# A change to a kernel

A Trainium2 kernel in raw Bass. Each change is traced through the code before it is run; then its result is given, and at the end why.

## The inputs

From the reference program:

~~~python
D_MODEL = 1024
BATCH = 1
SEQ = 256
DEPTH = 2
N_CONV_LAYERS = DEPTH // 2
N_ATTN_LAYERS = DEPTH - N_CONV_LAYERS
N_HEADS = 8
HEAD_DIM = D_MODEL // (2 * N_HEADS)
V_HEAD_DIM = 2 * HEAD_DIM
CONV_WIDTH = 31
FFN_CONV_WIDTH = 3
D_FF = ((8 * D_MODEL // 3 + 255) // 256) * 256
N_BUCKETS = 32
MAX_DISTANCE = 128
MAX_EXACT = N_BUCKETS // 2
Q_BLOCK = 128
EPS = 1e-6
N_MIXERS = 2
CHUNK = 64
RMS_EPS = 1e-6
RWKV_HEAD = 64
RWKV_HEADS = D_MODEL // RWKV_HEAD
DECAY_LORA = max(32, int(round(1.8 * D_MODEL ** 0.5 / 32)) * 32)
A_LORA = max(32, int(round(1.8 * D_MODEL ** 0.5 / 32)) * 32)
GATE_LORA = max(32, int(round(0.6 * D_MODEL ** 0.8 / 32)) * 32)
GN_EPS = 64e-5
N_SHIFT_MIX = 6
SGU_BLOCK = 128
D_SGU = D_MODEL
SGU_GROUPS = 8
SGU_GROUP_DIM = D_SGU // SGU_GROUPS
LN_EPS = 1e-5
D_FF_2 = -(-8 * D_MODEL // (3 * 256)) * 256
N_A = (DEPTH + 1) // N_MIXERS + (0 if N_MIXERS == 2 else 0)
N_B = DEPTH // N_MIXERS
_drawn_inputs = setup_inputs
def setup_inputs(seed=0):
    out = dict(first_inputs(seed))
    for name, value in second_inputs(seed + 1).items():
        if name != "x":
            out[name + "_2"] = value
    return out
def setup_inputs(seed=0):
    import zlib
    import numpy as np
    out = dict(_drawn_inputs(seed))
    spreads = {}
    factors = {'cm_b1': 2.966, 'rwkv_gn_b_2': 3.584, 'sgu_b_in_2': 4.847, 'sgu_ln_b_2': 8.0}
    for name, (base, spread) in spreads.items():
        noise = np.random.default_rng([zlib.crc32(name.encode()), seed]).standard_normal(out[name].shape)
        drawn = base * np.exp(spread * noise) if base else spread * noise
        out[name] = __import__('jax').numpy.asarray(drawn.astype(out[name].dtype))
    for name, factor in factors.items():
        out[name] = (out[name] * factor).astype(out[name].dtype)
    return out
~~~

## The kernel

This version passes the check below. Parts that the changes do not touch are left out, as marked.

~~~python
from contextlib import ExitStack
import math
import numpy as np
import concourse.bass as bass
from concourse import mybir
F32 = mybir.dt.float32
F32R = mybir.dt.float32r
ALU = mybir.AluOpType
ACT = mybir.ActivationFunctionType
AX_X = mybir.AxisListType.X
ds = bass.ds
P = 128
D = 1024
T = 256
DC = D // P
# ... lines 16 to 20 left out
HEADS = 8
HEAD_DIM = 64
# ... lines 23 to 44 left out
START, COUNT, TILES, OWN = {}, {}, {}, {}
# ... lines 46 to 58 left out
BESIDE_AT, FIRST_BESIDE = {}, {}
# ... lines 60 to 68 left out
LATE_MODS, LAST_MODS = FIRST_BESIDE["att_q"], FIRST_BESIDE["att_out"]
# ... lines 70 to 87 left out
COL = {}
# ... lines 89 to 121 left out
def program(nc, w8, w11, wmod, par, con, xin, relb, crow, lora_in, lora_out, sgu_ws, sgu_bs, out):
    scratch = nc.dram_tensor("rel_bias_rows", (HEADS, 384), F32, kind="Internal").ap()
    with ExitStack() as ctx:
        used = {}
        def S(name):
            if name not in used:
                used[name] = ctx.enter_context(nc.semaphore(name))
            return used[name]
# ... lines 130 to 147 left out
        inv = fixed("inv", [P, 2, T])
# ... lines 149 to 154 left out
        small = fixed("small", [P, 32])
# ... lines 156 to 162 left out
        def at(place, name, shape, dt=F32, plus=0):
            return nc.alloc_sbuf_tensor_at(name, shape, dt, offset=arena + (int(place * F) + plus) // 32 * 32)
# ... lines 165 to 167 left out
        OH = at(2, "OH", [P, DC, T], F32R)
        OL = at(3, "OL", [P, DC, T], F32R)
        tmp = at(4, "tmp", [P, 4, 2, T])
        GH = at(5, "GH", [P, FC, T], F32R)
        GL = at(5, "GL", [P, FC, T], F32R, plus=4 * FC * T)
        modraw = at(5, "modraw", [P, SLOTS, D], plus=8 * FC * T)
        cond = at(13, "cond", [P, D])
        modlate, modlast = at(0, "modlate", [P, 2, D]), at(5, "modlast", [P, 2, D])
        def mod_at(m, s):
            if not isinstance(m, int) or m < LATE_MODS:
                return modraw[:, s]
            return (modlate if m < LAST_MODS else modlast)[:, s - SLOTS + 2]
        upad = at(5, "upad", [P, DC, PAD + T])
        cv = at(7, "cv", [P, DC, T])
        diags = at(8, "diags", [P, 2, PE_TAPS, P])
        PH = at(5, "PH", [P, DC, T], F32R)
        PL = at(6, "PL", [P, DC, T], F32R)
        K = at(7, "K", [P, DC, T])
# ... lines 186 to 192 stand in the diff
        aT = at(3, "aT", [P, 2, T], plus=2048)
        O = at(4, "O", [P, HEADS, T])
        H = at(1, "H", [P, DC, T + 1])
        XX = at(0, "XX", [P, DC, T])
        RH2 = at(4, "RH2", [P, DC, T], F32R)
        RL2 = at(5, "RL2", [P, DC, T], F32R)
        xs = at(9, "xs", [P, DC, T]), at(7, "xs_a", [P, DC, T]), at(8, "xs_g", [P, DC, T])
# ... lines 200 to 230 left out
        X64 = (nc.alloc_sbuf_tensor_at("X64a", [P, RH, 2 * BLK], F32, offset=hi_at + half + 4096),
               at(1, "X64b", [P, RH, 2 * BLK], plus=4096))
# ... lines 233 to 243 left out
        wsT = at(8, "wsT", [P, DC, P], plus=4096)
        bsb = at(9, "bsb", [P, DC, P])
        ps01, ps23 = (ctx.enter_context(nc.psum_tensor(n, [P, 1024], F32)) for n in ("ps01", "ps23"))
        PS = [x[:, 512 * n:512 * (n + 1)] for x in (ps01, ps23) for n in range(2)]
# ... lines 248 to 256 left out
        ident, ones, heads_ones = const("ident"), const("ones"), const("heads")
# ... lines 258 to 261 left out
        mod_done = S("mod_done")
        par_landed, con_landed, x_landed = S("par_landed"), S("con_landed"), S("x_landed")
        operand_ready = S("operand_ready")
        ready_at, n = {}, 0
        for name in ("conv_up", "conv_down", "ffn0_up", "att_v", "att_q", "att_out", "ffn1_up", "rw_k", "rw_r",
# ... lines 267 to 280 left out
        def wait(eng, sem, value):
            if isinstance(value, int) and value <= 0:
                return
            eng.wait_ge(sem, value)
        def bodies(eng, name, body, peel_first=False, peel_last=False, peel_all=False):
# ... lines 286 to 317 left out
        def _(sp):
            sp.dma_start(cond[:], crow.to_broadcast([P, D])).then_inc(S("c_landed"), 16)
            def load_mod(m, s):
                wait(sp, mod_done, slot_free(m, s) if isinstance(m, int) else m)
# ... lines 322 to 326 left out
            def load_unit(name, i, r):
                kt = TILES[name]
                src = w8 if kt == KT else w11
                wait(sp, lo_made, START[name] - 3 + r + 4 * i)
# ... lines 331 to 335 left out
            def distance_biases():
                sp.wait_ge(S("bias_rows"), 1)
                sp.dma_start(scratch, xt[0:HEADS].rearrange("p a t -> p (a t)")[:, 0:384]).then_inc(S("rows_stored"), 16)
                sp.wait_ge(S("rows_stored"), 16)
                sp.wait_ge(mod_done, LATE_MODS)
                skewed = bass.AP(tensor=scratch.tensor, offset=0, ap=[[1, P], [384, HEADS], [1, T]])
                sp.dma_start(biasrev[:], skewed).then_inc(S("bias_landed"), 16)
# ... lines 343 to 375 left out
            for name in NAMES:
                if name == "conv_down":
                    sp.dma_start(con_sb[:, EARLY:NCONST], con[:, EARLY:NCONST]).then_inc(S("rest_landed"), 16)
                    sp.dma_start(small[0:32, 16:24], relb).then_inc(S("rest_landed"), 16)
# ... lines 380 to 391 left out
        def _(pe):
            def keep_busy(n, bank, width=T):
                for _ in range(n):
                    pe.matmul(PS[bank][:, 0:width], ones, con_sb[:, 0:width], start=True, stop=True)
            def early_taps(c, q):
                pe.wait_ge(S("diags_made"), c + 1)
                pe.wait_ge(evac_done, 2 * c + 2)
                wait(pe, S("cv_ready"), c - 1)
# ... lines 400 to 407 left out
            def layer(name, oh, ol, between=None, peel_first=False, fresh=False, after_chunk=None, beside=0):
                kt, start = TILES[name], START[name]
                down = kt == KT_DOWN
                def body(i, last):
                    for r in range(SLOTS):
                        u = start + 4 * i + r
                        k0 = kt * (r % 2) if down else 0
                        bank = PS[r - r % 2 if down else r]
                        pe.wait_ge(lo_made, u + 1)
                        if not (fresh and isinstance(i, int) and i == 0):
                            wait(pe, evac_done, u - 3)
                        elif r == 0:
                            pe.wait_ge(evac_done, start)
                        for k in range(kt):
                            if r == 0 or (down and r == 1):
                                pe.wait_ge(S("hidden_split") if down else operand_ready, ready_at[name] + k0 + k + 1)
                            w = slice(k * P, (k + 1) * P)
                            first = k == 0 and (not down or r % 2 == 0)
                            final = k == kt - 1 and (not down or r % 2 == 1)
                            pe.matmul(bank[:, 0:T], lo[:, r, w], oh[:, k0 + k], start=first, stop=False)
                            pe.matmul(bank[:, 0:T], hi[:, r, w], ol[:, k0 + k], start=False, stop=False)
                            ins = pe.matmul(bank[:, 0:T], hi[:, r, w], oh[:, k0 + k], start=False, stop=final)
                            if after_chunk and isinstance(i, int) and i == 0 and r == 0:
                                after_chunk(k)
                            if beside and isinstance(i, int) and i == 0 and r == 0 and k < kt - 1:
                                keep_busy(1, 7, beside)
                        ins.then_inc(mm_done, 1)
                        if between:
                            between(i, r)
                bodies(pe, name, body, peel_first=(start == 0) or peel_first)
            def sum_chunks(ready, base, src, columns, done):
                for c in range(DC):
                    if base and c:
                        keep_busy(1, 7)
# ... lines 442 to 446 left out
            def first_layer(name, n):
# ... lines 448 to 457 left out
                layer(name, OH, OL, between, peel_first=True, fresh=True, after_chunk=after_chunk)
            def out_layer(name, oh, ol, n, then):
# ... lines 460 to 464 left out
                keep_busy(then, 7)
            pe.wait_ge(con_landed, 16)
            norm(0)
            pe.wait_ge(mod_done, 11)
            keep_busy(14, 7)
            layer("conv_up", OH, OL, between_conv_units)
            keep_busy(5, 6)
# ... lines 472 to 476 left out
            keep_busy(2, 0)
# ... lines 478 to 481 left out
            keep_busy(9, 0)
            out_layer("conv_down", OH, OL, 0, 0)
            pe.wait_ge(S("rest_landed"), 32)
            pe.matmul(PS[6][0:HEADS, 0:384], small[0:32, 16:24], con_sb[0:32, CCOL["bucket"]:CCOL["bucket"] + 384],
                      start=True, stop=True).then_inc(S("rows_done"), 1)
            keep_busy(8, 7)
            norm(1)
            keep_busy(8, 7)
            layer("ffn0_up", OH, OL, peel_first=True, beside=P)
            out_layer("ffn0_down", GH, GL, 1, 13)
            first_layer("att_v", 2)
            layer("att_k", OH, OL)
            def transposes(count, src, banks, copied, done):
                for g in range(count):
                    wait(pe, copied, g - len(banks) + 1)
                    for q in range(4):
                        ins = pe.transpose(PS[banks[g % len(banks)]][:, q * P:(q + 1) * P], src(g, q), ident)
# ... lines 499 to 502 left out
            layer("att_q", PH, PL)
            pe.wait_ge(evac_done, START["att_out"])
            pe.wait_ge(S("vt_copied"), 4)
            pe.matmul(PS[5][:, 0:2], ones, small[:, 2:4], start=True, stop=True).then_inc(S("lam_sum"), 1)
            NA = 2 * HEADS
            def scores(n):
                h, qb = n // 2, n % 2
                nk = P * (qb + 1)
                wait(pe, S("att_exp"), 2 * n - 2)
                for c in range(2):
# ... lines 513 to 522 stand in the diff
                    scores(n + 1)
                if 1 <= n <= NA:
                    m = n - 1
                    pe.wait_ge(S("att_probs"), m + 1)
                    if m == 1:
                        pe.wait_ge(S("lam_ready"), 1)
                    wait(pe, S("aT_copied"), m - 1)
                    for kb in range(m % 2 + 1):
                        ins = pe.transpose(PS[4 + m % 2][:, kb * P:(kb + 1) * P], aa[:, m % 2, kb * P:(kb + 1) * P], ident)
                    ins.then_inc(S("aT_done"), 1)
                if n >= 2:
                    m = n - 2
                    pe.wait_ge(S("aT_copied"), m + 1)
                    wait(pe, S("o_copied"), m - 1)
                    for kb in range(m % 2 + 1):
                        ins = pe.matmul(PS[6 + m % 2][:, 0:P], VT[:, kb, (m // 2) * P:(m // 2 + 1) * P],
                                        aT[:, m % 2, kb * P:(kb + 1) * P], start=(kb == 0), stop=(kb == m % 2))
                    ins.then_inc(S("pv_done"), 1)
            for c in range(HEADS):
                pe.wait_ge(S("osq_ready"), c + 1)
                w = CCOL["whole_row"] + 7 - c
                ins = pe.matmul(PS[0][0:HEADS, 0:T], con_sb[:, w:w + HEADS], SQ[:, c], start=(c == 0), stop=(c == HEADS - 1))
            ins.then_inc(S("ostat_done"), 1)
# ... lines 546 to 554 stand in the diff
            layer("ffn1_up", OH, OL, peel_first=True, beside=P)
            out_layer("ffn1_down", GH, GL, 3, 10)
            norm(4)
            keep_busy(20, 7)
            def half_sums(dst, src, c):
                w = CCOL["half_row"] + 14 - 2 * c
                return pe.matmul(dst, con_sb[:, w:w + RH], src, start=(c == 0), stop=(c == DC - 1))
            def spread_halves(dst, head_rows, rows, c):
                return pe.matmul(dst, head_rows[:, c * P:(c + 1) * P], rows, start=True, stop=True)
            def kk_sum(c):
                pe.wait_ge(S("kksq_ready"), c + 1)
                half_sums(PS[4][0:RH, 0:T], (root, inv)[c % 2][:, 0], c).then_inc(S("kk_summed"), 1)
# ... lines 567 to 569 left out
            layer("rw_k", OH, OL, kk_sums, peel_first=True, beside=P)
# ... lines 571 to 587 left out
            for j in range(3 * DC):
                bank = PS[5 + j % 3]
                wait(pe, S("lora2_used"), j - 2)
                if j < 2 * DC:
                    c, b = j // 2, j % 2
                    rows = slice(LORA * b, LORA * (b + 1))
                    pe.wait_ge(S("lora1_used"), b + 1)
                    ins = pe.matmul(bank[:, 0:T], l2[rows, 0, c * P:(c + 1) * P], root[rows, 0], start=True, stop=True)
                else:
# ... lines 597 to 599 left out
                    ins = pe.matmul(bank[:, 0:T], l2[:, 2, c * P:(c + 1) * P], inv[:, 0], start=False, stop=True)
                ins.then_inc(S("lora2_done"), 1)
            def kk_spreads(i, r):
# ... lines 603 to 607 left out
                for c in range(3 * k, min(3 * k + 3, DC)):
                    wait(pe, S("kk_ready"), c - 2)
                    spread_halves(PS[5 + c % 3][:, 0:T], head_rows_k, inv[0:RH, 1], c).then_inc(S("kk_spread"), 1)
            layer("rw_r", RH2, RL2, kk_spreads, peel_first=True)
# ... lines 612 to 636 left out
            for g in range(8):
                wait(pe, S("rwt_copied"), g - 3)
# ... lines 639 to 684 left out
            def z_part(k):
                tb, g = PAIRS[k]
                pe.wait_ge(S("apb_made"), 2 * k + 2)
                wait(pe, S("yc_copied"), k)
# ... lines 689 to 787 left out
            for c in range(DC):
                wait(pe, S("gn_scaled"), c - 2)
                spread_halves(PS[5 + c % 3][:, 0:T], head_rows_y, inv[0:RH, 0], c).then_inc(S("gn_spread"), 1)
# ... lines 791 to 816 left out
            for g in range(DC):
                wait(pe, S("sgu_used"), g - 1)
# ... lines 819 to 825 left out
        def _(act):
            def weights_hi(name, i, r, kt):
# ... lines 828 to 830 left out
                wait(act, mm_done, u - 3)
                act.activation(hi[:, s, 0:kt * P], raw[:, s, 0:kt * P], ACT.Copy).then_inc(hi_made, 1)
            def layer(name, evacuate, peel_first=False, hold=False):
                start, kt, nxt = START[name], TILES[name], next_tiles(name)
                def body(i, last):
                    for r in range(SLOTS):
                        if not (last and r >= LEAD):
                            weights_hi(name, i, r, kt)
                        elif nxt and not hold:
                            weights_hi(name, i, r, nxt)
                        evacuate(i, r, start + 4 * i + r)
                bodies(act, name, body, peel_first=peel_first or start == 0, peel_last=(nxt != kt or start == 0))
            def copy_out(dst, func=ACT.Copy, b=None, scale=1.0):
                def evacuate(i, r, u):
                    act.wait_ge(mm_done, u + 1)
                    c = 4 * i + r
                    o = dst[:].rearrange("p c t -> p (c t)")[:, ds(T * c, T)]
                    if b is None:
                        ins = act.activation(o, PS[r][:, 0:T], func, scale=scale)
                    else:
                        ins = act.activation(o, PS[r][:, 0:T], func, bias=par_sb[:, ds(COL[b[0]] + b[1] + c, 1)])
                    ins.then_inc(evac_done, 1)
                return evacuate
# ... lines 854 to 878 left out
            def take_root(dst, sums, mean, e, summed, count, done):
                act.wait_ge(summed, count)
                act.activation(dst, sums, ACT.Sqrt, scale=mean, bias=e).then_inc(done, 1)
            def scaled_hi(n, gain):
                for c in range(0, DC, 2):
                    wait_x(act, n - 1, c)
                    for k in (c, c + 1):
                        act.activation(OH[:, k], X[:, k], ACT.Copy, scale=gain(k)).then_inc(S("oh_ready"), 1)
# ... lines 887 to 897 left out
            def norm(n, shifts=()):
                if n:
                    x_root(n)
                for dst, shift, base in shifts:
                    for c in range(DC):
# ... lines 903 to 907 left out
                        ins.then_inc(S("oh_ready"), 1)
            pair0 = {n: FC * k for k, n in enumerate(UP)}
            flatpar = par_sb
            def conv_ffn_up(name, l):
                def evacuate(i, r, u):
# ... lines 913 to 917 left out
                    wait(act, S("prod_made"), pair - 1)
                    act.activation(tmp[:, kind, q], PS[r][:, 0:T], ACT.Identity, scale=flatpar[:, ds(w, 1)],
                                   bias=flatpar[:, ds(b, 1)]).then_inc(S("tap2_made"), 1)
# ... lines 921 to 924 left out
                layer(name, evacuate, peel_first=(l == 0))
            def glu_up(name, n):
# ... lines 927 to 935 left out
                layer(name, evacuate, peel_first=True)
# ... lines 937 to 941 left out
            def diagonals(c, q):
                wait(act, S("taps_done"), c - 1)
                for j in range(PE_TAPS):
                    ins = act.activation(diags[:, q, j], ident, ACT.Copy, scale=par_sb[:, ds(COL["cm_dw"] + j * DC + c, 1)])
# ... lines 946 to 948 left out
            for s in range(LEAD):
                act.wait_ge(raw_landed[s], 16)
                act.activation(hi[:, s, 0:KT * P], raw[:, s, 0:KT * P], ACT.Copy).then_inc(hi_made, 1)
            norm(0, [(OH, 0, 0)])
            def conv_up(i, r, u):
                if r % 2:
                    act.wait_ge(mm_done, u + 1)
                    c = 2 * i + r // 2
                    wait(act, evac_done, START["conv_up"] + 4 * i + r - 3)
                    act.activation(tmp[:, 0, r // 2], PS[r][:, 0:T], ACT.Sigmoid,
                                   bias=par_sb[:, ds(COL["cm_b1"] + DC + c, 1)]).then_inc(S("glu_gate"), 1)
# ... lines 960 to 967 left out
            for c in range(DC):
                act.wait_ge(S("cv_scaled"), c + 1)
                act.activation(Y[:, c], cv[:, c], ACT.Silu, bias=col("cm_ln_b", c)).then_inc(S("cv_silu"), 1)
                act.wait_ge(S("cv_silu"), c + 1)
                act.activation(OH[:, c], Y[:, c], ACT.Copy).then_inc(S("oh_ready"), 1)
            layer("conv_down", with_square(0, False, own_gain(0), True))
            residual(0)
            norm(1, [(OH, 24, DC)])
# ... lines 976 to 982 left out
            layer("att_v", values_root, peel_first=True)
            def query_hi(c):
                act.wait_ge(S("ht_ready"), 2 * DC + c + 1)
                act.activation(PH[:, c], HT[:, c], ACT.Identity, bias=mods[:, 48 + c:49 + c]).then_inc(S("oh_ready"), 1)
            def queries_hi(i, r, u):
                if 4 * i + r:
                    query_hi(4 * i + r - 1)
# ... lines 990 to 996 stand in the diff
            for n in range(NA + 2):
                if n < NA:
                    nk, s = P * (n % 2 + 1), n % 2
                    act.wait_ge(S("att_negmax"), n + 1)
                    wait(act, S("att_probs"), n - 1)
                    for c in range(2):
                        act.activation(pr[:, s, c, 0:nk], PS[2 * s + c][:, 0:nk], ACT.Exp, scale=-1.0,
                                       bias=small[:, 8 + 2 * s + c:9 + 2 * s + c],
                                       accum_out=small[:, 12 + 2 * s + c:13 + 2 * s + c]).then_inc(S("att_exp"), 1)
                if 1 <= n <= NA:
                    m = n - 1
                    nk = P * (m % 2 + 1)
                    act.wait_ge(S("aT_done"), m + 1)
                    wait(act, S("pv_done"), m - 1)
                    act.activation(aT[:, m % 2, 0:nk], PS[4 + m % 2][:, 0:nk], ACT.Copy).then_inc(S("aT_copied"), 1)
                if n >= 2:
                    m = n - 2
                    act.wait_ge(S("pv_done"), m + 1)
                    act.activation(O[:, m // 2, (m % 2) * P:(m % 2 + 1) * P], PS[6 + m % 2][:, 0:P], ACT.Copy
                                   ).then_inc(S("o_copied"), 1)
                    if m % 2:
# ... lines 1018 to 1026 stand in the diff
            conv_ffn_up("ffn1_up", 1)
            layer("ffn1_down", with_square(3, True, own_gain(3)))
            residual(3)
            norm(4)
            def mixed_hi(n, dst, chunks):
                for c in chunks:
                    act.wait_ge(S("xt_ready"), DC * n + c + 1)
                    act.activation(dst[:, c], xt[:, c % 4], ACT.Copy).then_inc(S("xh_ready"), 1)
            mixed_hi(0, OH, range(DC))
            def keys_out(i, r, u):
                k = 4 * i + r
                act.wait_ge(mm_done, u + 1)
                wait(act, S("kk_summed"), k - 1)
                act.activation((root, inv)[k % 2][:, 0], PS[r][:, 0:T], ACT.Square, scale=col("k_k", k)
                               ).then_inc(S("kksq_ready"), 1)
                act.activation(K_[:, k], PS[r][:, 0:T], ACT.Copy).then_inc(evac_done, 1)
                if k >= 4:
                    mixed_hi(1, RH2, range(2 * (k - 4), 2 * (k - 4) + 2))
            layer("rw_k", keys_out, peel_first=True)
# ... lines 1046 to 1049 left out
            act.activation(root[LORA:P, 0], PS[1][LORA:P, 0:T], ACT.Copy).then_inc(S("lora1_used"), 1)
            act.preload_act_table(ACT.Sigmoid)
            mixed_hi(2, OH, range(DC))
# ... lines 1053 to 1055 left out
            act.activation(inv[:, 0], PS[3][:, 0:T], ACT.Sigmoid).then_inc(S("lora1_used"), 1)
            for j in range(3 * DC):
                act.wait_ge(S("lora2_done"), j + 1)
                src = PS[5 + j % 3][:, 0:T]
                if j == 2 * DC:
                    act.activation(inv[0:RH, 1], PS[4][0:RH, 0:T], ACT.Sqrt).then_inc(S("kkroot_ready"), 1)
                    act.preload_act_table(ACT.Exp)
                if j >= 2 * DC:
                    ins = act.activation(G_[:, j - 2 * DC], src, ACT.Copy)
                elif j % 2 == 0:
                    ins = act.activation(W_[:, j // 2], src, ACT.Sigmoid, bias=col("w0", j // 2))
                else:
                    ins = act.activation(A_[:, j // 2], src, ACT.Sigmoid, bias=col("a0", j // 2))
                ins.then_inc(S("lora2_used"), 1)
            def decays(i, r, u):
                k = 4 * i + r
                if k < 2:
                    for g in (2 * k, 2 * k + 1):
                        act.wait_ge(S("cum_ready"), g + 1)
                        act.activation(E1[:, 4 * g:4 * g + 4], cum[:, 4 * g:4 * g + 4], ACT.Exp, scale=-KAPPA
                                       ).then_inc(S("e1_ready"), 1)
                        act.wait_ge(S("e1_ready"), g + 1)
                        act.activation(E2[:, 4 * g:4 * g + 4], cum[:, 4 * g:4 * g + 4], ACT.Exp, scale=KAPPA
                                       ).then_inc(S("e2_ready"), 1)
                copy_out(R_)(i, r, u)
                if k in (5, 7):
                    act.wait_ge(S("abt_made"), 2 * (k // 3))
                    for c in range(4 * (k // 7), 4 * (k // 7) + 4):
                        act.activation(A_[:, c], A_[:, c], ACT.Identity, scale=col("k_a", c), bias=mid_ka[:, c:c + 1]
                                       ).then_inc(S("key_scale"), 1)
            layer("rw_r", decays, peel_first=True)
            def flat(x):
                return x.rearrange("p q t -> p (q t)")
            def at_copy(n):
                act.wait_ge(S("at_done"), n + 1)
                act.activation(flat(AT[:, 4 * n:4 * n + 4]), PS[4 + n % 4][:, :], ACT.Copy).then_inc(S("at_copied"), 1)
            for n in range(4):
                at_copy(n)
            def values_out(i, r, u):
# ... lines 1095 to 1097 left out
                if k == 1:
# ... lines 1099 to 1101 left out
                    for b in range(NB):
                        rows = slice(BLK * b, BLK * (b + 1))
                        act.activation(Dg[rows], AT[rows, :, rows], ACT.Copy).then_inc(S("dg_made"), 1)
                copy_out(V_)(i, r, u)
            layer("rw_v", values_out, peel_first=True, hold=True)
            for g in range(8):
                act.wait_ge(S("rwt_done"), g + 1)
                dst = (VR if g < 4 else Btok)[:, (g % 4) // 2, (g % 2) * 512:(g % 2 + 1) * 512]
                act.activation(dst, PS[g % 4][:, :], ACT.Copy).then_inc(S("rwt_copied"), 1)
# ... lines 1111 to 1131 left out
            for k, (tb, g) in enumerate(PAIRS):
                act.wait_ge(S("z_done"), k + 1)
                act.activation(Zs[:].rearrange("p b q i -> p (b q i)"), PS[7][:, :], ACT.Copy).then_inc(S("z_copied"), 1)
                act.wait_ge(S("u_done"), k + 1)
                act.activation(Us[:].rearrange("p b q i -> p (b q i)"), PS[3][:, :], ACT.Copy).then_inc(S("u_copied"), 1)
                act.wait_ge(S("yc_done"), k + 1)
                act.activation(Yc[:, 2 * g:2 * g + 4, tb * P:(tb + 1) * P], PS[7][:, :].rearrange("p (q t) -> p q t", q=4),
                               ACT.Copy).then_inc(S("yc_copied"), 1)
# ... lines 1140 to 1146 left out
            for c in range(DC):
                act.wait_ge(S("yg_ready"), c + 1)
                act.activation(OH[:, c], Yc[:, c], ACT.Copy).then_inc(S("oh_ready"), 1)
# ... lines 1150 to 1168 left out
            def gate_norm(i, r, u):
# ... lines 1170 to 1177 left out
                if k in (5, 6):
                    for c in range(4 * (k - 5), 4 * (k - 5) + 4):
                        act.wait_ge(S("v_scaled"), c + 1)
                        act.activation(Vs_[:, c], Vs_[:, c], ACT.Identity, bias=col("sgu_ln_b", c)).then_inc(S("vn_ready"), 1)
            layer("sgu_u", gate_norm, peel_first=True)
            for g in range(4):
                act.wait_ge(S("vnt_done"), g + 1)
                act.activation(VNT[:, g // 2, 4 * (g % 2):4 * (g % 2) + 4].rearrange("p g c -> p (g c)"),
                               PS[4 + g][:, :], ACT.Copy).then_inc(S("vnt_copied"), 1)
            for c in range(DC):
                act.wait_ge(S("us_ready"), c + 1)
                act.activation(OH[:, c], Us_[:, c], ACT.Copy).then_inc(S("oh_ready"), 1)
# ... lines 1190 to 1196 left out
        def _(dve):
            chain = Chain(dve, S("dve_chain"))
            stt = dve.scalar_tensor_tensor
# ... lines 1200 to 1205 left out
            def mod_unit(m, s, landed):
                dve.wait_ge(mod_landed[s], 16 * landed)
                stt(out=mod_at(m, s), in0=mod_at(m, s), scalar=1.0, in1=cond[:], op0=ALU.mult, op1=ALU.mult,
                    accum_out=mod_sums[:, ds(m, 1)]).then_inc(mod_done, 1)
            def layer(name, evacuate=None, peel_all=False, peel_first=False, hold=False):
                start, kt, nxt = START[name], TILES[name], next_tiles(name)
                def body(i, last):
                    for r in range(SLOTS):
                        if not (last and r >= LEAD):
                            weights_lo(name, i, r, kt)
                        elif nxt and not hold:
                            weights_lo(name, i, r, nxt)
                        if evacuate:
                            evacuate(i, r, start + 4 * i + r)
                        for m, s, landed in riders(name, i, r):
                            mod_unit(m, s, landed)
                if peel_all:
                    for i in range(COUNT[name] // SLOTS):
                        body(i, i == COUNT[name] // SLOTS - 1)
                else:
                    bodies(dve, name, body, peel_first=peel_first, peel_last=(nxt != kt))
# ... lines 1227 to 1229 left out
            def residual(n, next_gain=None):
                invert(inv[:, 0], root[:, 0], S("yroot_ready"), n + 1)
                pairs = DC // 2
                def scale(p):
                    dve.tensor_tensor(Y[:, 2 * p:2 * p + 2], Y[:, 2 * p:2 * p + 2],
                                      inv[:, 0].unsqueeze(1).to_broadcast([P, 2, T]), ALU.mult).then_inc(S("y_scaled"), 1)
# ... lines 1236 to 1255 left out
            oh_count = [0]
            def scaled_lo(c, gain):
                oh_count[0] += 1
                dve.wait_ge(S("oh_ready"), oh_count[0])
                stt(out=OL[:, c], in0=X[:, c], scalar=gain(c), in1=OH[:, c].bitcast(F32), op0=ALU.mult, op1=ALU.subtract
                    ).then_inc(operand_ready, 1)
            def late_inverse(n):
                invert(inv[:, 1], root[:, 1], S("xroot_ready"), n + 1)
            def low_part(src, h, l, c, shift=None):
                oh_count[0] += 1
                dve.wait_ge(S("oh_ready"), oh_count[0])
                if shift is None:
                    ins = dve.tensor_tensor(l[:, c], src[:, c], h[:, c].bitcast(F32), ALU.subtract)
                else:
                    ins = stt(out=l[:, c], in0=src[:, c], scalar=mods[:, shift + c:shift + c + 1],
                              in1=h[:, c].bitcast(F32), op0=ALU.add, op1=ALU.subtract)
                ins.then_inc(operand_ready, 1)
# ... lines 1273 to 1286 left out
            def modulation(first, count, done):
                dve.wait_ge(mod_done, done)
# ... lines 1289 to 1375 left out
            dve.tensor_tensor(xt[0:HEADS].rearrange("p a t -> p (a t)")[:, 0:384], PS[6][0:HEADS, 0:384],
                              con_sb[0:HEADS, CCOL["future"]:CCOL["future"] + 384], ALU.add).then_inc(S("bias_rows"), 1)
            pair0 = {n: FC * k for k, n in enumerate(UP)}
            def product(q, pair, a, b):
                dve.wait_ge(S("silu_made"), pair + 1)
                wait(dve, S("hidden_split"), pair - 1)
                dve.tensor_tensor(tmp[:, 3, q], a, b, ALU.mult).then_inc(S("prod_made"), 1)
            def conv_ffn_up(name, l):
                units0 = 2 * FC * l
                def evacuate(i, r, u):
# ... lines 1386 to 1390 left out
                    stt(out=t[:, 1:], in0=PS[r][:, 0:T - 1], scalar=par_sb[:, ds(w + 2 * FC, 1)], in1=t[:, 1:],
                        op0=ALU.mult, op1=ALU.add).then_inc(S("tap1_made"), 1)
                    dve.wait_ge(S("tap1_made"), unit + 1)
                    stt(out=t[:, 2:], in0=PS[r][:, 0:T - 2], scalar=par_sb[:, ds(w, 1)], in1=t[:, 2:],
# ... lines 1395 to 1398 left out
                layer(name, evacuate, peel_first=(l == 0))
            def glu_up(name, n):
                def evacuate(i, r, u):
# ... lines 1402 to 1408 left out
                    dve.tensor_tensor(tmp[:, 0, q], PS[r - 1][:, 0:T], inv[:, 1], ALU.mult).then_inc(S("gate_scaled"), 1)
                    dve.tensor_tensor(tmp[:, 1, q], PS[r][:, 0:T], inv[:, 1], ALU.mult).then_inc(evac_done, 2)
                    dve.wait_ge(evac_done, u + 1)
                    product(q, pair, tmp[:, 2, q], tmp[:, 1, q])
                layer(name, evacuate, peel_first=True)
# ... lines 1414 to 1423 left out
            def normed_out(dst, k):
                dve.wait_ge(mm_done, START["att_v" if dst is V else "att_k"] + k + 1)
                dve.tensor_tensor(dst[:, k], PS[k % 4][:, 0:T], inv[:, 1], ALU.mult).then_inc(evac_done, 1)
# ... lines 1427 to 1434 left out
            def queries_input(i, r, u):
                c = 4 * i + r
                normed_out(K, c)
                stt(out=HT[:, c], in0=X[:, c], scalar=ngain[:, 2, c:c + 1], in1=inv[:, 1], op0=ALU.mult, op1=ALU.mult
                    ).then_inc(S("ht_ready"), 1)
                if c >= 2:
                    low_part(HT, PH, PL, c - 2, 48)
            layer("att_k", queries_input, peel_all=True)
            for c in (DC - 2, DC - 1):
                low_part(HT, PH, PL, c, 48)
            for g in range(4):
                dve.wait_ge(S("vt_done"), g + 1)
                dve.tensor_copy(VT[:, g // 2, (g % 2) * 512:(g % 2 + 1) * 512], PS[4 + g][:, :]
                                ).then_inc(S("vt_copied"), 1)
# ... lines 1449 to 1455 stand in the diff
            dve.tensor_scalar(small[:, 7:8], small[:, 6:7], -LAMBDA_INIT, None, ALU.add).then_inc(S("lam_ready"), 1)
            dve.wait_ge(S("lam_ready"), 1)
            neg_lam = small[:, 7:8]
            NA = 2 * HEADS
            rs = small[:, 24:28]
            for n in range(NA + 1):
                if n < NA:
                    h, qb, s = n // 2, n % 2, n % 2
                    nk = P * (qb + 1)
                    wait(dve, S("att_exp"), 2 * n - 2)
                    dve.wait_ge(S("att_scores"), n + 1)
                    dve.tensor_reduce(small[:, 8 + 2 * s:10 + 2 * s],
                                      (ps01, ps23)[s][:, :].rearrange("p (c n) -> p c n", c=2)[:, :, 0:nk], AX_X, ALU.min
                                      ).then_inc(S("att_negmax"), 1)
                if n >= 1:
                    m, s = n - 1, (n - 1) % 2
                    nk = P * (s + 1)
                    dve.wait_ge(S("att_exp"), 2 * m + 2)
                    chain.link(dve.reciprocal(rs[:, 2 * s:2 * s + 2], small[:, 12 + 2 * s:14 + 2 * s]))
                    wait(dve, S("aT_done"), m - 1)
                    chain.link(dve.tensor_scalar(aa[:, s, 0:nk], pr[:, s, 1, 0:nk], rs[:, 2 * s + 1:2 * s + 2], neg_lam,
                                                 ALU.mult, ALU.mult))
                    stt(out=aa[:, s, 0:nk], in0=pr[:, s, 0, 0:nk], scalar=rs[:, 2 * s:2 * s + 1], in1=aa[:, s, 0:nk],
                        op0=ALU.mult, op1=ALU.add).then_inc(S("att_probs"), 1)
            chain.link(dve.tensor_scalar(small[:, 0:1], col("subln_g"), 1.0 - LAMBDA_INIT, None, ALU.mult))
            for name in ("att_v", "att_k", "att_q"):
                next_modulation(name)
            gate_gain(2, 5 * DC)
# ... lines 1484 to 1496 stand in the diff
            next_modulation("att_out")
            gate_gain(3, 7 * DC)
            conv_ffn_up("ffn1_up", 1)
            layer("ffn1_down")
            residual(3)
            invert(inv[:, 1], root[:, 1], S("xroot_ready"), 5)
            chain.add(dve.memset(H[:, :, 0:1], 0.0))
            def mixed(dst, j, c, sem):
                stt(out=dst, in0=XX[:, c], scalar=col("mix", DC * j + c), in1=H[:, c, 1:], op0=ALU.mult, op1=ALU.add
                    ).then_inc(sem, 1)
            def mixed_xt(j, n, c):
                wait(dve, operand_ready, ready_at["rw_k"] + DC * n + c - 3)
                mixed(xt[:, c % 4], j, c, S("xt_ready"))
            def mixed_lo(n, h, l, c):
                dve.wait_ge(S("xh_ready"), DC * n + c + 1)
                dve.tensor_tensor(l[:, c], xt[:, c % 4], h[:, c].bitcast(F32), ALU.subtract).then_inc(operand_ready, 1)
            for p in range(DC // 2 + 1):
                c = 2 * p
                if c < DC:
                    for k in (c, c + 1):
                        stt(out=H[:, k, 1:], in0=X[:, k], scalar=col("norm_g2", k), in1=inv[:, 1], op0=ALU.mult, op1=ALU.mult
# ... lines 1518 to 1521 left out
                    dve.tensor_tensor(XX[:, c:c + 2], H[:, c:c + 2, 0:T], H[:, c:c + 2, 1:], ALU.subtract
# ... lines 1523 to 1526 left out
                if p:
                    for k in (c - 2, c - 1):
                        mixed_lo(0, OH, OL, k)
# ... lines 1530 to 1547 left out
            for c in range(DC + 2):
                if c < DC:
                    mixed_xt(2, 2, c)
                if c >= 2:
                    mixed_lo(2, OH, OL, c - 2)
# ... lines 1553 to 1561 left out
            for g in range(4):
                js = slice(4 * g, 4 * g + 4)
                dve.tensor_tensor(cum[:, js], cum[:, js], mid[:, 0, js].unsqueeze(2).to_broadcast([P, 4, P + 1]), ALU.subtract
                                  ).then_inc(S("cum_ready"), 1)
            dve.wait_ge(S("kkroot_ready"), 1)
            chain.link(dve.tensor_scalar(inv[0:RH, 1], inv[0:RH, 1], 1e-12, None, ALU.max))
            dve.reciprocal(inv[0:RH, 1], inv[0:RH, 1]).then_inc(S("kkinv_ready"), 1)
# ... lines 1569 to 1660 left out
            def gram_masks(k, b, p):
                dve.wait_ge(S("gram_done"), 2 * k + b % 2 + 1)
                wait(dve, S("yc_done"), k - 1)
# ... lines 1664 to 1688 left out
            for tb in range(2):
                dve.wait_ge(S("level_done"), tb + 3)
                dve.tensor_copy(TT[2 * BLK:3 * BLK, RH * tb:RH * (tb + 1), 3 * BLK:],
                                blocks_of(PS[2 * tb + 1], slice(2 * BLK, 3 * BLK), BLK)).then_inc(S("level_by_dve"), 1)
            tt_base(2)
            for tb in range(2):
                dve.wait_ge(S("level_done"), tb + 5)
                dve.tensor_copy(X64[tb][RN:P, 8:], blocks_of(PS[2 * tb + 1], slice(RN, P), RN)).then_inc(S("level_by_dve"), 1)
# ... lines 1697 to 1718 left out
            for g in range(4):
                dve.wait_ge(S("gnsum_done"), g + 1)
                y = Yc[:, 2 * g:2 * g + 2].rearrange("p c t -> p (c t)")
                stt(out=y, in0=PS[g][:, :], scalar=-1 / RN, in1=y, op0=ALU.mult, op1=ALU.add).then_inc(S("gn_centred"), 1)
# ... lines 1723 to 1725 left out
            dve.reciprocal(inv[0:RH, 0], root[0:RH, 0]).then_inc(S("gninv_ready"), 1)
# ... lines 1727 to 1741 left out
            def gelu_input(k, start):
                dve.wait_ge(mm_done, start + k + 1)
                dve.wait_ge(evac_done, start + k - 3)
                dve.tensor_tensor(tmp[:, k % 4, 0], PS[k % 4][:, 0:T], inv[:, 1], ALU.mult).then_inc(S("gelu_input"), 1)
# ... lines 1746 to 1774 left out
            for g in range(DC):
                dve.wait_ge(S("spatial_done"), g + 1)
                t = xt[:, g % 2].rearrange("p (n i) -> p n i", n=2)
                dve.tensor_tensor(t, PS[6 + g % 2][:, 0:T].rearrange("p (n i) -> p n i", n=2),
                                  bsb[:, g].unsqueeze(1).to_broadcast([P, 2, P]), ALU.add).then_inc(S("sgu_used"), 1)
# ... lines 1780 to 1790 left out
        def _(pool):
            def add_up(n):
                for c in range(1, DC - 1):
                    pool.wait_ge(S("ysq_ready"), DC * n + c + 1)
                    wait(pool, S("sq_added"), (DC - 2) * n + c - 1)
# ... lines 1796 to 1815 left out
            def make_head_rows(dst):
                pool.tensor_copy(dst.rearrange("p (h i) -> p h i", h=RH),
                                 ident[0:RH, 0:RH].unsqueeze(2).to_broadcast([RH, RH, RN])).then_inc(S("head_rows_made"), 1)
            pool.wait_ge(operand_ready, ready_at["rw_v"] + DC)
# ... lines 1820 to 1909 left out
~~~

## The check

Each version is built for the chip and then run in the instruction-level simulator with its race detector on. The run must end, and the outputs must be finite and agree with the reference within bounds. A version can fail by a data race, a semaphore race, a deadlock, NaN or inf, wrong values, a read of memory that it has not written, or a refusal by the build. The simulator fills memory that was never written with NaN and refuses most reads of bytes that still belong to an earlier tile.

## Change 1, to the kernel above

~~~diff
--- before.py
+++ after.py
@@ -186,7 +186,9 @@
         Q = at(8, "Q", [P, DC, T])
         V = at(9, "V", [P, DC, T])
         VT = at(10, "VT", [P, 2, D])
-        bias = at(11, "bias", [P, HEADS, T])
+        bias_hi = at(11, "bias_hi", [P, HEADS, T], F32R)
+        bias_lo = at(0, "bias_lo", [P, HEADS, T], F32R)
+        ident_r = at(3, "ident_r", [P, P], F32R, plus=4096)
         biasrev = at(12, "biasrev", [P, HEADS, T])
         pr = at(2, "pr", [P, 2, 2, T], plus=4096)
         aa = at(3, "aa", [P, 2, T])
@@ -513,10 +515,11 @@
                     rows = slice(HEAD_DIM * c, HEAD_DIM * (c + 1))
                     pe.matmul(PS[2 * (n % 2) + c][:, 0:nk], Q[rows, h, qb * P:(qb + 1) * P], K[rows, h, 0:nk],
                               start=True, stop=False)
-                for c in range(2):
-                    ins = pe.matmul(PS[2 * (n % 2) + c][:, 0:nk], ident, bias[:, h, T - nk:T], start=False, stop=True)
+                for part, last in ((bias_hi, False), (bias_lo, True)):
+                    for c in range(2):
+                        ins = pe.matmul(PS[2 * (n % 2) + c][:, 0:nk], ident_r[:], part[:, h, T - nk:T], start=False, stop=last)
                 ins.then_inc(S("att_scores"), 1)
-            pe.wait_ge(S("att_scaled"), 1)
+            pe.wait_ge(S("att_scaled"), 3)
             scores(0)
             for n in range(NA + 2):
                 if n + 1 < NA:
@@ -546,9 +549,11 @@
             keep_busy(4, 7)
             pe.wait_ge(S("oinv_ready"), 1)
             for c in range(HEADS):
-                wait(pe, S("o_normed"), c - 2)
-                pe.matmul(PS[1 + c % 3][:, 0:T], ident[0:HEADS, c:c + 1].to_broadcast([HEADS, P]), inv[0:HEADS, 0],
-                          start=True, stop=True).then_inc(S("o_spread"), 1)
+                wait(pe, S("o_normed"), c // 2 - 2)
+                pe.matmul(PS[5 + c // 2 % 3][:, c % 2 * T:(c % 2 + 1) * T], ident[0:HEADS, c:c + 1].to_broadcast([HEADS, P]),
+                          inv[0:HEADS, 0], start=True, stop=True).then_inc(S("o_spread"), 1)
+                if c % 2:
+                    keep_busy(1, 1)
             out_layer("att_out", OH, OL, 2, 10)
             norm(3)
             keep_busy(8, 7)
@@ -990,7 +995,15 @@
             layer("att_k", queries_hi, peel_first=True)
             query_hi(DC - 1)
             act.wait_ge(evac_done, START["att_q"])
-            layer("att_q", copy_out(Q, scale=-HEAD_DIM ** -0.5))
+            queries_out = copy_out(Q, scale=-HEAD_DIM ** -0.5)
+            def queries_and_biases(i, r, u):
+                queries_out(i, r, u)
+                if 4 * i + r == COUNT["att_q"] - 3:
+                    act.activation(ident_r[:], ident, ACT.Copy).then_inc(S("att_scaled"), 1)
+                if 4 * i + r == COUNT["att_q"] - 2:
+                    act.wait_ge(S("bias_landed"), 16)
+                    act.activation(bias_hi[:], biasrev[:, :, ::-1], ACT.Copy, scale=-1.0).then_inc(S("att_scaled"), 1)
+            layer("att_q", queries_and_biases, peel_first=True)
             act.wait_ge(S("lam_sum"), 1)
             act.activation(small[:, 4:6], PS[5][:, 0:2], ACT.Exp).then_inc(S("lam_exp"), 1)
             NA = 2 * HEADS
@@ -1018,9 +1031,9 @@
                         act.wait_ge(S("o_copied"), m + 1)
                         act.activation(SQ[:, m // 2], O[:, m // 2], ACT.Square).then_inc(S("osq_ready"), 1)
             take_root(root[0:HEADS, 0], PS[0][0:HEADS, 0:T], 1 / P, eps[0:HEADS], S("ostat_done"), 1, S("oroot_ready"))
-            for c in range(DC):
-                act.wait_ge(S("o_normed"), c + 1)
-                act.activation(OH[:, c], O[:, c], ACT.Copy).then_inc(S("oh_ready"), 1)
+            for p in range(DC // 2):
+                act.wait_ge(S("o_normed"), p + 1)
+                act.activation(OH[:, 2 * p:2 * p + 2], O[:, 2 * p:2 * p + 2], ACT.Copy).then_inc(S("oh_ready"), 2)
             layer("att_out", with_square(2, False, own_gain(2)))
             residual(2)
             norm(3, [(OH, 48 + 24, 3 * DC)])
@@ -1449,7 +1462,10 @@
             def turn_bias(i, r, u):
                 if 4 * i + r == COUNT["att_q"] - 1:
                     dve.wait_ge(S("bias_landed"), 16)
-                    dve.tensor_scalar(bias[:], biasrev[:, :, ::-1], -1.0, None, ALU.mult).then_inc(S("att_scaled"), 1)
+                    dve.wait_ge(S("att_scaled"), 2)
+                    dve.wait_ge(mod_done, LAST_MODS)
+                    stt(out=bias_lo[:], in0=biasrev[:, :, ::-1], scalar=-1.0, in1=bias_hi[:].bitcast(F32), op0=ALU.mult,
+                        op1=ALU.subtract).then_inc(S("att_scaled"), 1)
             layer("att_q", turn_bias, peel_all=True)
             dve.wait_ge(S("lam_exp"), 1)
             chain.link(dve.tensor_tensor(small[:, 6:7], small[:, 5:6], small[:, 4:5], ALU.subtract))
@@ -1484,13 +1500,18 @@
             scale_gain(3, 6 * DC)
             dve.wait_ge(S("oroot_ready"), 1)
             dve.reciprocal(inv[0:HEADS, 0], root[0:HEADS, 0]).then_inc(S("oinv_ready"), 1)
-            for c in range(DC + 2):
-                if c < DC:
-                    dve.wait_ge(S("o_spread"), c + 1)
-                    stt(out=O[:, c], in0=O[:, c], scalar=small[:, 0:1], in1=PS[1 + c % 3][:, 0:T], op0=ALU.mult, op1=ALU.mult
+            for p in range(DC // 2 + 1):
+                if p < DC // 2:
+                    dve.wait_ge(S("o_spread"), 2 * p + 2)
+                    y = O[:, 2 * p:2 * p + 2].rearrange("p c t -> p (c t)")
+                    stt(out=y, in0=y, scalar=small[:, 0:1], in1=PS[5 + p % 3][:, :], op0=ALU.mult, op1=ALU.mult
                         ).then_inc(S("o_normed"), 1)
-                if c >= 2:
-                    low_part(O, OH, OL, c - 2)
+                if p:
+                    last = slice(2 * p - 2, 2 * p)
+                    oh_count[0] += 2
+                    dve.wait_ge(S("oh_ready"), oh_count[0])
+                    dve.tensor_tensor(OL[:, last], O[:, last], OH[:, last].bitcast(F32), ALU.subtract
+                                      ).then_inc(operand_ready, 2)
             layer("att_out", peel_all=True)
             residual(2)
             norm(3, [(own_gain(ngain, 3), OH, OL, 48 + 24)])
~~~

### Trace

1. The diff, hunk by hunk.
 - Buffers: `bias` becomes `bias_hi` (place 11) and `bias_lo` (place 0). `ident_r` is added at place 3 plus 4096.
 - PE scores: one fp32 identity matmul per c becomes two F32R ones, and `att_scaled` is awaited at 3.
 - PE spreads: chunk pairs go to banks 5, 6, 7, with `keep_busy(1, 1)`.
 - ACT att_q: writes `ident_r` at unit 5 and `bias_hi` at unit 6.
 - ACT after attention: OH by pairs, `oh_ready` +2.
 - DVE `turn_bias`: writes `bias_lo` after `att_scaled` 2 and `mod_done` LAST_MODS.
 - DVE norm: O by pairs, OL by pairs, `operand_ready` +2.

2. Do the new buffers overlap live data? `bias_hi` and `bias_lo` take 8·256·4 = 8192 bytes each, which fits in one place. In place 3, `aa` takes bytes 0-2047, `aT` 2048-4095 and `ident_r` 4096-4607, so those three are disjoint. OL covers all these bytes and is read by att_k's matmuls. The `ident_r` write follows `queries_out` for unit 5, which waits for `mm_done` past all of att_k. TensorE matmuls complete in program order, as the Trainium skill's TensorE page states, so the OL reads are over.

3. Is place 11 free at unit 6? `modraw` begins 8·22·256 = 45056 bytes after place 5, at about place 10.4, and its four 4096-byte slots end at about 12.4. ACT first waits `bias_landed` 16. SP issues that DMA only after `sp.wait_ge(mod_done, LATE_MODS)`, and later mods go to `modlate` or `modlast`. The users of `modraw` are therefore finished through this chain.

4. Is place 0 free for `bias_lo`? `modlate` is [P, 2, D] = 8192 bytes, the same bytes as `bias_lo`. Its users are mods LATE_MODS to LAST_MODS−1. `dve.wait_ge(mod_done, LAST_MODS)` covers their loads and in-place updates, and the next mods land in `modlast`. XX comes after ffn1. The places of SQ, Y and HT are in lines left out; nothing printed puts them at place 0.

5. Can that `mod_done` wait block itself? In the DVE body, `evacuate(...)` runs before `for m, s, landed in riders(name, i, r)`, and `mod_done` is incremented only by DVE. A rider of att_q at i=1, r=3 would stand behind the wait and hang the engine. Riders on units 0 to 6 have already been issued and satisfy it. `riders` and `BESIDE_AT` are left out, so the position of the last att_q mod is not printed. This stays open as the main risk.

6. `att_scaled` values: ACT gives 1 (ident_r, unit 5) and 2 (bias_hi, unit 6). DVE waits 2, then gives 3. PE waits 3. Only ACT can supply the first two, since DVE's increment lies behind its own wait, so no different increment can meet a wait. Each name has its writer before PE's first `scores(0)`.

7. Does `4 * i + r == COUNT["att_q"] - 3` evaluate in Python? COUNT is 8, so the units are i=0 and i=1. With `peel_first=True`, i=0 is peeled and one trip is left. `decays` and `keys_out` test `k in (5, 7)` and `k >= 4` under the same call form with eight units, and these tests need an integer i=1. Units 5 and 6 are therefore reached as integers.

8. Can ACT at unit 6 starve the bias DMA? SP needs `bias_rows`, already given in an earlier layer, and `mod_done` LATE_MODS, given by riders before att_q. DVE can finish att_k without ACT's unit 6. SP's call position is left out; SP weight loads wait for `lo_made` about three units back, and ACT's `weights_hi` for the unit precedes its evacuate. No printed cycle appears.

9. Values: hi = F32R(−rev) and lo = −rev − hi, with both read in the same reversed order. The sum in PSUM restores the old bias to better than a single F32R. `ident_r` holds exact 0 and 1. Flags for bank c: the QK matmul starts, hi has start=False and stop=False, lo has stop=True. No second start falls in that bank. Both matmul operands are F32R and the output is fp32. ACT reads and writes SBUF only. The bias stt has both SBUF inputs on partition 0.

10. Spread banks. c=0,1 go to bank 5, c=2,3 to bank 6, c=4,5 to bank 7, and c=6,7 to bank 5 again. At c=6 the wait is 3−2 = 1, so `o_normed` 1 has freed bank 5. Each pair uses columns 0:256 and 256:512. The second start=True clears bits and not data, per the skill's PSUM page, and neither half accumulates further. DVE waits `o_spread` 2p+2 (2, 4, 6, 8), so it never reads a bank while its second half is written.

11. Earlier readers of banks 5, 6 and 7 were ACT's aT and O copies. PE has waited `osq_ready` 8, behind `o_copied` 16 and the aT copies. `keep_busy(1, 1)` writes bank 1, last read by DVE's min and ACT's exp, both finished through `att_probs`. Could att_out touch bank 7 while DVE reads pair 2? In `layer`, bank 7 is written within unit 0 only if `beside` is set, and its default is 0; the `out_layer` call is left out. After unit 0, `operand_ready` for k=7 implies every `o_normed`.

12. Pair counts. ACT for p=0..3 waits `o_normed` 1..4 and adds 2 each. DVE at p=1 waits base+2, at p=4 base+8. `operand_ready` gains 2·4 = 8, which matches PE's k+1 up to 8 and later `ready_at` bases. `oh_count` also gains 8, so norm(3) stays aligned. DVE's read of its own O lies behind `oh_ready`, given after `o_normed`, so a semaphore covers the same-engine read.

13. OH over `pr`, and OL over `aa`, `aT` and `ident_r`: both writes come after `o_spread`, which PE gives after all scores, transposes and PV products. These close.

14. Weighing: the riskiest new access is the write of `bias_lo` over `modlate`. `dve.wait_ge(mod_done, LAST_MODS)` closes it as a race. The same line could hang if an att_q rider sits on the last unit, which printed lines do not show. Semaphore counts, banks and values all agree, so the forecast is a pass, with a hang as the main alternative.

Verdict before the run: it passes the check (chance of passing: 60 in 100).

### Result

The version passed the check. It also gave the right result on a Trainium2 chip.

## Why change 1 passed

A near version failed with a data race:

~~~text
RaceCondition: Single-core race (core 0)
WRITE(bias_lo_90) without proper synchronization with prior op WRITE(modlate_78) which is DVE instruction #589, but this WRITE is only synchronized with DVE instructions through #587.
[cut]
~~~

From that version to this one:

~~~diff
--- before.py
+++ after.py
@@ -1464,4 +1464,5 @@
                     dve.wait_ge(S("bias_landed"), 16)
                     dve.wait_ge(S("att_scaled"), 2)
+                    dve.wait_ge(mod_done, LAST_MODS)
                     stt(out=bias_lo[:], in0=biasrev[:, :, ::-1], scalar=-1.0, in1=bias_hi[:].bitcast(F32), op0=ALU.mult,
                         op1=ALU.subtract).then_inc(S("att_scaled"), 1)
~~~

The easiest place to break is `bias_lo`. `at(0, "bias_lo", ...)` and `at(0, "modlate", [P, 2, D])` share the same 8192 bytes of each partition. `mod_unit` writes `modlate` in place on DVE, and the only completion signal printed for it is `mod_done`.

The near version kept the waits on `bias_landed` 16 and `att_scaled` 2. Neither comes from the last in-place write: one is a DMA's, the other ACT's. Its message says that WRITE(bias_lo_90) was ordered with DVE only through #587, while WRITE(modlate_78) is #589. The single differing line, `dve.wait_ge(mod_done, LAST_MODS)`, waits for every unit that `mod_at` places in `modlate`; later ones go to `modlast`. The rule, from the message, is that two writes on the DVE queue to the same bytes still need a completed wait or an explicit drain. The Trainium skill's VectorE page likewise says the DRAIN is no data-visibility fence, though its measurements are of reads after writes. The pass shows that the wait is reached and met.

The rest holds by count. `att_scaled` rises 1 and 2 on ACT, then 3 on DVE, and PE waits 3. Of banks 5, 6 and 7 only bank 5 is used twice, at c = 6 after `o_normed` 1, and both `oh_ready` and `operand_ready` gain 8. On the chip, only the passing version was run; the near version there is not run.

The trace in hindsight. The forecast was right, for the right cause: step 4 named the overlap of `bias_lo` with `modlate` and the `mod_done` wait that closes it, and the near version's message confirms that pair. 

Step 5 left open whether a rider on the last att_q unit could stand behind the wait and hang DVE; `riders` is not printed, and the result settles that none needed for LAST_MODS does. Steps 7 and 8 also rested on left-out lines, `bodies` and the place of the bias DMA in SP's program; the run settles those too. Step 4 could not see where SQ, Y and HT lie, and the pass shows no clash there that the race detector reports.

To carry over. When a change puts a new buffer over one that the same VectorE queue writes in place, check for a wait or an explicit drain that covers the last such write, and, where the wait counts only that queue's own increments, that every increment it counts is issued before the wait.
